# A change to a kernel

A Trainium2 kernel in raw Bass. Each change is traced through the code before it is run; then its result is given, and at the end why.

## The inputs

From the reference program:

~~~python
D_MODEL = 1024
BATCH = 1
SEQ = 256
DEPTH = 1
HEAD_DIM = 64
DSA_HEADS = 16
DSA_KV_DIM = 64
IDX_HEADS = 8
IDX_DIM = 32
DSA_TOPK = 256
NSA_HEADS = 16
NSA_KV_HEADS = 2
NSA_GROUP = NSA_HEADS // NSA_KV_HEADS
CMP_BLOCK = 32
CMP_STRIDE = 16
SEL_BLOCK = 64
SEL_TOPN = 4
WINDOW = 512
SSD_INNER = 2 * D_MODEL
SSD_HEAD_DIM = 64
SSD_HEADS = SSD_INNER // SSD_HEAD_DIM
SSD_GROUPS = 4
SSD_HPG = SSD_HEADS // SSD_GROUPS
SSD_STATE = 128
SSD_CONV_DIM = SSD_INNER + 2 * SSD_GROUPS * SSD_STATE
CONV_WIDTH = 4
SSD_CHUNK = 128
D_FF = 4 * D_MODEL
Q_BLOCK = 128
EPS = 1e-6
NEG = -1e30
IN_SPLITS = (DSA_HEADS * HEAD_DIM, DSA_KV_DIM, DSA_KV_DIM, IDX_HEADS * IDX_DIM, IDX_DIM, IDX_HEADS,
             NSA_HEADS * HEAD_DIM, 6 * NSA_KV_HEADS * HEAD_DIM, 3 * NSA_HEADS,
             SSD_INNER, SSD_CONV_DIM, SSD_HEADS, 3 * D_MODEL)
D_IN = sum(IN_SPLITS)
DEPTH_2 = 2
EPS_RMS = 1e-6
EPS_LN = 1e-5
W_CONV = D_MODEL
CONV_K = 31
W_POOL = D_MODEL
POOL_WINDOWS = (2, 4, 8, 16)
def setup_inputs(seed=0):
    out = dict(first_inputs(seed))
    for name, value in second_inputs(seed + 1).items():
        if name != "x":
            out[name + "_2"] = value
    return out
def setup_inputs(seed=0):
    import zlib
    import numpy as np
    out = dict(_drawn_inputs(seed))
    spreads = {}
    factors = {'dsa_q_norm': 8.0,
     'dsa_k_norm': 8.0,
     'nsa_q_norm': 8.0,
     'nsa_k_norm': 8.0,
     'nsa_cmp_pos': 8.0,
     'ssd_conv_b': 3.809,
     'ssd_d': 6.833,
     'ssd_norm_g': 5.202,
     'norm2_g': 3.207,
     'norm_even_2': 7.798,
     'conv_a_b_2': 61.642,
     'ln_a_g_2': 64.0,
     'ln_a_b_2': 64.0,
     'pool_b_2': 31.372,
     'pool_scale_2': 2.826,
     'norm_odd_2': 39.04,
     'conv_c_b_2': 36.08,
     'b_rg_2': 195.674,
     'b_ig_2': 64.0,
     'final_norm_2': 23.088}
    for name, (base, spread) in spreads.items():
        noise = np.random.default_rng([zlib.crc32(name.encode()), seed]).standard_normal(out[name].shape)
        drawn = base * np.exp(spread * noise) if base else spread * noise
        out[name] = jnp.asarray(drawn.astype(out[name].dtype))
    for name, factor in factors.items():
        out[name] = (out[name] * factor).astype(out[name].dtype)
    return out
~~~

## The kernel

This version passes the check below. Parts that the changes do not touch are left out, as marked.

~~~python
from contextlib import ExitStack
import concourse.bass as bass
from concourse import mybir
F32 = mybir.dt.float32
F32R = mybir.dt.float32r
ALU = mybir.AluOpType
ACT = mybir.ActivationFunctionType
AX = mybir.AxisListType
P = 128
S = 256
NT = S // P
D = 1024
KD = D // P
HD = 64
NEG = -1e30
MARK = -3e38
TOPK = 64
SCALE = HD ** -0.5
N_CMP = 15
SSD_H = 32
FFC = 4 * D // P
LRU_H = 12
CONV_K = 31
WINDOWS = (2, 4, 8, 16)
RING = 5
HIS = 3
AHEAD = 2
TOK = 408
TOK_IW, TOK_NG, TOK_DT, TOK_DV, TOK_VS, TOK_VW = 0, 8, 56, 88, 152, 280
COLUMNS = [("norm1", 8), ("dq_g", 1), ("dk_g", 1), ("nq_g", 1), ("nk_g", 3), ("cmp_pos", 64),
# ... lines 31 to 38 left out
NCOLS = _n
PHASES = [("iq", 2, 8), ("ik", 1, 8), ("dk", 1, 8), ("kc", 1, 8), ("vc", 1, 8), ("ks", 1, 8), ("kw", 1, 8),
          ("dq", 8, 8), ("nq", 8, 8), ("xbc", 24, 8), ("sz", 16, 8), ("mg", 24, 8),
          ("br_dsa", 8, 8), ("br_nsa", 8, 8), ("br_ssd", 8, 16),
          ("ff1", 32, 8), ("val_glu", 16, 8), ("b_val", 8, 8), ("b_gate", 8, 8),
          ("a_gate", 8, 8), ("pool", 8, 2), ("xr", 12, 8), ("gate", 12, 8)]
ON_VECTOR = {"br_dsa", "br_nsa", "br_ssd", "ff1", "xr"}
TOKENS = {"w_out": 4, "ff2": 16, "even_yb": 4, "even_ya": 4, "odd_out": 6}
TOKEN_TAG = {"w_out": "mix", "ff2": "ff", "even_yb": "yb", "even_ya": "ya", "odd_out": "ly"}
CLOSES = {1: "w_out", 2: "ff2", 3: "even_ya", 4: "odd_out"}
ON_POOL = {"ly": 9, "ya": 6}
TWICE = {"xbc", "sz", "a_gate", "b_gate", "gate", "pool"}
LATE_TAG = {"iq": "h0u", "ik": "h0u", "dk": "h0u", "kc": "h0u", "vc": "h0u", "ks": "h0u", "kw": "h0u", "val_glu": "h2u"}
HEAD = [("job", "iq", 0), ("job", "iq", 1), ("job", "ik", 0), ("job", "dk", 0), ("job", "kc", 0), ("job", "vc", 0),
        ("job", "ks", 0), ("job", "kw", 0)]
LATE = HEAD + [("job", "val_glu", j) for j in range(6)]
GAIN = {"h0u": "norm1", "y": "ssd_g", "h1": "norm2", "h2u": "even_g", "h3u": "odd_g"}
TURNED = {"h1": 1, "h2u": 2, "h3u": 3}
HF_ROUND = {0: 0, 2: 1, 3: 2}
PLAIN = {"b_val", "pool"}
XT, HH, HL, DQ, NQ, SZ, XB, MGA, MGB, XD = 0, 8, 16, 24, 32, 40, 56, 80, 88, 96
KCP, DK, KC, VC, KS, KW = 40, 44, 45, 46, 47, 48
WTOK, HF0 = 56, 69
WCMP = 80
RL, IDX = 96, 100
IQ, IKZ = 112, 114
XW, HST = 112, 116
HF = 116
FFH, FFL, FFR, FFS = 24, 56, 88, 92
UB, VA, TA, AC, GA, GB, BV, DP, YA, YB, YAL, YBL, SQ = 24, 33, 41, 49, 57, 65, 73, 82, 90, 98, 106, 33, 114
XC, U2, WG, H3L, GG, LA, W1, H3H, LYH, LYL = 24, 36, 48, 84, 60, 72, 96, 108, 36, 72
ARENA = 124
def opening(steps):
    out, at = [], 0
    for s in steps:
        if s[0] == "job":
            n = {name: k for name, _, k in PHASES}[s[1]]
            out += [s] * ((at + n + 7) // 8 - (at + 7) // 8)
            at += n
        elif s[0] == "tm" and s[4] == 0:
            assert at % 8 == 0
            out.append(s)
            at += 8
    assert at % 8 == 0
    return out
def schedule():
    out = []
    jobs = {name: [("job", name, i) for i in range(n)] for name, n, _ in PHASES}
    def token_parts(name):
        n = TOKENS[name]
        return [(u, t) for u in range(n) for t in range(NT)]
    def residual(q, tag=None):
        name, n = CLOSES[q], TOKENS[CLOSES[q]]
        for half in range(2):
            for u, t in token_parts(name):
                out.append(("tm", name, half, u, t))
                if half == 1 and u == 0 and tag:
                    out.append(("xt", q, 0, t))
                if half == 1 and (u, t) == (1, 0) and tag:
                    for c in range(4):
                        out.extend([("split", tag, c), ("lo", tag, c)])
                    if q > 1:
                        out.extend([("xcopy", q, 0), ("xcopy", q, 1)])
# ... lines 102 to 116 left out
        for c in range(4, 8):
            out.extend([("split", tag, c), ("lo", tag, c)])
        out.append(("sq", q, 1, 1))
        if q > 1:
# ... lines 121 to 124 left out
    for c in range(8):
        out += [("split", "h0u", c), ("lo", "h0u", c)]
    out += [("units", 1)] + [("nsq", 0, c) for c in range(8)] + [("halves",), ("fills", 1)]
    for n, job in enumerate(HEAD):
# ... lines 129 to 137 left out
        if n >= 4:
            out += [("split", "h0", 2 * n - 8), ("split", "h0", 2 * n - 7)]
    out += [("scale", HEAD[7])]
    out += [("ksq", 0), ("ksq", 1), ("tok", 0), ("qsq", 0), ("cmp_in", 1), ("qap", 0), ("ksq", 2),
# ... lines 142 to 145 left out
    for n, job in enumerate(jobs["dq"] + jobs["nq"]):
# ... lines 147 to 192 left out
    at = 0
    for n, job in enumerate(wide):
# ... lines 195 to 238 left out
    for n, job in enumerate(order):
# ... lines 240 to 332 left out
def psum_tenants(steps):
    turns = {"proj": [], "score": [], "turn": [], "pv": [], "mean": []}
    where = {}
    def add(group, key, readers):
        where[key] = (group, len(turns[group]))
        turns[group].append(readers)
    for s in steps:
        k = s[0]
        if k == "job":
            add("proj", s, "D" if s[1] in ON_VECTOR else "AD" if s[1] in TWICE or s[1] == "val_glu" and s[2] % 2 else "A")
        elif k == "tm" and s[3] == 0:
            add("proj", ("out", s[1], s[2], s[4]), "D")
        elif k == "xt" and s[3] == 0:
            for b in (2 * s[2], 2 * s[2] + 1):
# ... lines 347 to 349 left out
        elif k in ("tok", "cmp_mm", "idx", "st"):
            add("score", s, "A")
        elif k in ("sA", "pA", "cbt"):
# ... lines 353 to 358 left out
        elif k in ("vcmp", "pT", "sB", "btr"):
# ... lines 360 to 366 left out
        elif k in ("norm", "acum", "ynorm"):
# ... lines 368 to 371 left out
def program(nc, x_t, x_tok, w_stream, w_tok, w_cmp, w_rgi, cols, rows, g_rows, out):
    steps = schedule()
    where, turns = psum_tenants(steps)
    slots = {"proj": 3, "score": 2, "turn": 1, "pv": 1, "mean": 1}
    blocks, first, unit_at = {}, {}, {}
    at, milestone, used, filled_at = 0, 0, {}, {}
    for s in steps:
        if s[0] == "job":
# ... lines 380 to 386 left out
            at += n
            filled_at[s] = milestone
        elif s[0] == "tm":
            _, name, fh, u, t = s
            if t == 0:
                unit_at[name, fh, u] = at // 8
                at += 8
            milestone += 1
            used[unit_at[name, fh, u]] = milestone
            if u == TOKENS[name] - 1:
                filled_at["out", name, fh, t] = milestone
    n_units = at // 8
    assert at % 8 == 0 and w_stream.shape[0] == n_units
    with ExitStack() as ctx:
        def sb(name, shape):
            return ctx.enter_context(nc.sbuf_tensor(name, shape, F32))
        def psum(name, shape):
            return ctx.enter_context(nc.psum_tensor(name, shape, F32))
        sems = {}
        def sem(name):
            if name not in sems:
                sems[name] = ctx.enter_context(nc.semaphore(name))
            return sems[name]
        def under(name, shape, back):
            return nc.alloc_sbuf_tensor_at(name, shape, F32R, offset=nc.sbuf_base - back)
        arena = sb("arena", [P, ARENA, S])
        arena_r = [under(f"arena_r{c}", [P, 4, S], (ARENA - c) * S * 4) for c in range(0, ARENA, 4)]
        ring = sb("ring", [P, RING, 8, P])
        ring_lo = under("ring_lo", [P, RING, 8, P], RING * 8 * P * 4)
        ring_hi = ctx.enter_context(nc.sbuf_tensor("ring_hi", [P, HIS, 8, P], F32R))
        par = sb("par", [P, NCOLS])
        row = sb("row", [P, 2 * SSD_H])
        tok = sb("tok", [P, NT, TOK])
        sbuf_s = sb("sbuf_s", [P, 4, 512])
        sbuf_t = sb("sbuf_t", [P, 2, 512])
        th = sb("th", [P, 3, S])
        sqb = sb("sqb", [P, 2, S])
        root = sb("root", [P, 2, S])
        rinv = sb("rinv", [P, S])
        kk_d = sb("kk_d", [P, 2, S])
        kk_s = sb("kk_s", [P, 2, 2, S])
        kk_w = sb("kk_w", [P, 2, 2, S])
        kk_c = sb("kk_c", [P, 2, 2, 32])
        kcr = sb("kcr", [P, 2, 2, 32])
        vcl = sb("vcl", [P, 4, P])
        run = sb("run", [64, P])
        wide_a = sb("wide_a", [P, 512])
        pc = arena[:, RL:RL + 2, :].rearrange("p c s -> p (c s)").rearrange("p (h n) -> p h n", n=32)
        ec = arena[:, RL + 2, :].rearrange("p (h n) -> p h n", n=16)
        rq = sb("rq", [P, 64])
        nrq = sb("nrq", [P, 64])
        pct = arena[:, IQ:IQ + 4, :].rearrange("p (t c) s -> p t (c s)", t=NT)
# ... lines 439 to 456 left out
        dec = sb("dec", [P, 32])
        half = sb("half", [P, 188])
        lnst = sb("lnst", [P, 60])
        m8 = sb("m8", [P, 8])
        srow = sb("srow", [P, 4, 8])
        crow = row[:, 0:48].rearrange("p (r h) -> p r h", r=3)
        g_row = kk_s[:, :, :, :].rearrange("p t a s -> p (t a s)")
        diag = root[:, 0, :].rearrange("p (t n) -> p t n", t=NT)
        wtmp = kk_w[:, :, :, :].rearrange("p a b s -> p a (b s)")[:, :, 0:272]
        bank = {"proj": [psum(f"p_proj{i}", [P, 512]) for i in range(3)],
                "score": [psum(f"p_score{i}", [P, 512]) for i in range(2)],
                "turn": [psum("p_turn", [P, 512])]}
        bank["pv"] = [psum("p_pv", [P, 512])]
        bank["mean"] = [psum("p_mean", [P, 512])]
        xth = bank["mean"][0][:, 0:S]
        rin = bank["mean"][0][:, S:2 * S]
        filled = {g: sem(f"{g}_filled") for g in turns}
        gate_reads = [sum("D" in r for r in turns["proj"][:where[s][1] + 1]) for s in steps
                      if s[0] == "job" and s[1] in ("sz", "a_gate", "b_gate", "gate")]
        read = {(g, e): sem(f"{g}_read_{'act' if e == 'A' else 'dve'}") for g in turns for e in "AD"}
        w_in = [sem(f"w_in{i}") for i in range(RING)]
        def A(c, n=1):
            return arena[:, c, :] if n == 1 else arena[:, c:c + n, :]
        def R(c):
            return arena_r[c // 4][:, c % 4, :]
        def flat(c, n):
            return arena[:, c:c + n, :].rearrange("p c s -> p (c s)")
        wtok = flat(WTOK, 13)[:, 0:8 * TOK].rearrange("p (k n) -> p k n", k=8)
        wcmp = flat(WCMP, 8).rearrange("p (v m e) -> p v m e", v=2, m=16)
        kcp = flat(KCP, 4)[:, 0:2 * 32 * N_CMP].rearrange("p (v m g n) -> p v m g n", v=2, m=16, g=2)
        ikz = arena[:, IKZ:IKZ + 4, :]
        xd = [flat(XD + 8 * t, 8) for t in range(NT)]
        xw, hst = flat(XW, 4), flat(HST, 8)
        run_wide = [xw[:, 0:512], xw[:, 512:1024], wide_a[:, :]]
        run_d = nc.dram_tensor("run_d", (64, P), F32, kind="Internal").ap()
        ub = flat(UB, 9)[:, 0:8 * (S + 30)].rearrange("p (c s) -> p c s", c=8)
        wrgi = flat(WG, 12).rearrange("p (h m n) -> p h m n", h=12, m=2)
        bv = flat(BV, 9)[:, 0:8 * (S + 16)].rearrange("p (c s) -> p c s", c=8)
        def col(name, i=0):
            return par[:, AT[name] + i:AT[name] + i + 1]
        def gate_of(j):
            if j < 16:
                return A((MGA if j < 8 else MGB) + j % 8)
            return [kk_w[:, 0, 0, :], kk_w[:, 0, 1, :], kk_w[:, 1, 0, :], kk_w[:, 1, 1, :],
                    caus[:, 0, :], caus[:, 1, :], sqb[:, 1, :], root[:, 1, :]][j - 16]
        def ln_bank(b):
            return (bank["score"] + bank["turn"] + bank["pv"])[b]
        def ln_gate(c):
            return ln_bank(c % 4)[:, S * (c // 4):S * (c // 4) + S]
# ... lines 506 to 508 left out
        def lru_sum(h):
            at = (bank["turn"] + bank["pv"] + bank["score"])[h // 2 % 4]
            return at[:, S * (h % 2):S * (h % 2) + S]
        def slot(key):
            g, n = where[key]
            return bank[g][n % slots[g]][:, 0:256 if g == "mean" else 512]
        def turn(key):
            return where[key][1]
        def x_at(half, t):
            return sbuf_s[:, 2 * t + half, :]
        def turned(q, c):
            return slot(("xT", q, 2 * (c // 4) + c % 2))[:, S * (c // 2 % 2):S * (c // 2 % 2) + S]
        def stat(q, what, n=1, at=0):
            k = 8 * q + {"sum": 0, "mean": 4, "inv": 6}[what] + at
            return small[:, k:k + n]
        def out_at(half, t):
            return flat(HF + 4 * t + 2 * half, 2)
        def readers_done(eng, key):
            g, n = where[key]
            prev = n - slots[g]
            if prev >= 0:
                for e in turns[g][prev]:
                    eng.wait_ge(read[g, e], sum(e in r for r in turns[g][:prev + 1]))
        def was_read(eng, key, reader="A"):
            g, n = where[key]
            eng.wait_ge(read[g, reader], sum(reader in r for r in turns[g][:n + 1]))
        parts = {"h0u": (lambda c: A(XT + c), lambda c: R(DQ + c), lambda c: R(NQ + c), None, "G"),
                 "y": (lambda c: A(XB + c), lambda c: R(SZ + c), lambda c: R(XB + c), None, "G"),
                 "h1": (lambda c: turned(1, c), lambda c: R(XD + c), lambda c: R(XD + 8 + c), None, "G"),
                 "h2u": (lambda c: turned(2, c), lambda c: R(YA + c), lambda c: R(YAL + c), None, "G"),
                 "h3u": (lambda c: turned(3, c), lambda c: R(HH + c), lambda c: R(HL + c), None, "G"),
                 "h0": (lambda c: A(HF0 + c), lambda c: R(HH + c), lambda c: R(HL + c), "hf_ready", "P"),
                 "h2": (lambda c: A(HF + c), lambda c: R(HH + c), lambda c: R(HL + c), "hf_ready", "P"),
                 "h3": (lambda c: A(HF + c), lambda c: R(H3H + c), lambda c: R(H3L + c), "hf_ready", "P"),
                 "dsa": (lambda c: A(DQ + c), lambda c: R(HH + c), lambda c: R(DQ + c), None, "DP"),
                 "nsa": (lambda c: A(NQ + c), lambda c: R(HL + c), lambda c: R(NQ + c), None, "D"),
                 "mix": (lambda c: A(MGA + c), lambda c: R(HH + c), lambda c: R(HL + c), "mixf_ready", "P"),
                 "ff": (lambda c: A(FFS + c % 4), lambda c: R(FFH + c), lambda c: R(FFL + c), "ffs_ready", "D"),
                 "ya": (lambda c: A(SQ + c), lambda c: R(YA + c), lambda c: R(YAL + c), "yaf_ready", "P"),
                 "yb": (lambda c: A(GB + c), lambda c: R(YB + c), lambda c: R(YBL + c), "ybf_ready", "P"),
                 "ly": (lambda c: A(GG + c), lambda c: R(LYH + c), lambda c: R(LYL + c), "lyf_ready", "P")}
        def source_count(tag, c):
            return c + 1 + (8 * HF_ROUND[int(tag[1])] if tag[0] == "h" else 0)
# ... lines 552 to 557 left out
        def on_gpsimd(u):
            if unit_of[u] in ("br_dsa", "dq", "nq", "val_glu", "b_gate", "a_gate", "xr"):
                return True
            if unit_of[u] == "even_yb" and unit_half[u] == 0:
                return True
            if unit_of[u] == "iq":
                return hi_turn[u] == 1
            if unit_of[u] in ("xbc", "gate"):
                return hi_turn[u] % 3 > 0
            return hi_turn[u] % 2 == 0
# ... lines 568 to 571 left out
        def remainder(eng, u):
            eng.wait_ge(sem("w_hi_ready"), hi_turn[u])
            return eng.tensor_tensor(ring_lo[:, u % RING, :, :].rearrange("p k n -> p (k n)"),
                                     ring[:, u % RING, :, :].rearrange("p k n -> p (k n)"),
                                     ring_hi[:, hi_slot[u], :, :].rearrange("p k n -> p (k n)").bitcast(F32),
                                     ALU.subtract)
        def part_remainder(eng, tag, c):
            src, hi, lo, _, _ = parts[tag]
            eng.wait_ge(sem(f"hi_{tag}"), c + 1)
            return eng.tensor_tensor(lo(c), src(c), hi(c).bitcast(F32), ALU.subtract)
        qn = [(A(DK), S, 52), (A(KS), S, 54), (A(KW), S, 55),
              (kcr[:, 0, :, :].rearrange("p g n -> p (g n)"), 64, 53)]
        def soft(i):
            if i < 16:
                return i // 8, i % 8, kk_d[:, :, :], DQ, dmask, TOK_DV, None
            u, kind = (i - 16) // 2, (i - 16) % 2
            t, c = u // 8, u % 8
            g = c // 4
            kk = (kk_w if kind else kk_s)[:, g, :, :]
            return t, c, kk, NQ, caus, (TOK_VW if kind else TOK_VS) + 64 * g, kind + 1
        CONSTS, ZEROS, IKZ_ZEROS = 5 + 4 * 16, 21, 17
        SMALL_ZEROS = 14
        block = ctx.enter_context(nc.Block())
        @block.sync
        def _(sp_eng):
            sp_eng.dma_start(par[:, :], cols).then_inc(sem("par_in"), 16)
            for u in range(n_units):
# ... lines 599 to 604 left out
                if u >= RING:
                    sp_eng.wait_ge(filled["proj"], used[u - RING])
                if u == first["job", "br_ssd", 4] // 8:
                    sp_eng.wait_ge(sem("pv_done"), 64)
# ... lines 609 to 625 left out
            def note(semaphore):
                n = str(semaphore.name)
                counts[n] = counts.get(n, 0) + 1
                last[:] = [semaphore, counts[n]]
            def settle():
                if last:
                    pool.wait_ge(*last)
                    last.clear()
            def link(ins):
                ins.then_inc(sem("pool_chain"), 1)
                note(sem("pool_chain"))
                settle()
            n = [0]
            def const(ins):
                ins.then_inc(consts, 1)
                note(consts)
                n[0] += 1
# ... lines 643 to 736 left out
        def _(act):
            act.dma_start(row[:, :], rows).then_inc(sem("row_in"), 16)
            counts, last = {}, []
            def note(semaphore):
                n = str(semaphore.name)
                counts[n] = counts.get(n, 0) + 1
                last[:] = [semaphore, counts[n]]
            def settle():
                if last:
                    act.wait_ge(*last)
                    last.clear()
            def link(ins):
                ins.then_inc(sem("act_chain"), 1)
                note(sem("act_chain"))
                settle()
            def take(key):
                act.wait_ge(filled[where[key][0]], turn(key) + 1)
                return slot(key)
# ... lines 755 to 757 left out
            for s in steps:
# ... lines 759 to 785 left out
                elif k == "spread":
                    ps = take(("norm", s[1]))
                    act.activation(rinv[:, :], ps, ACT.Copy).then_inc(read["mean", "A"], 1); note(read["mean", "A"])
                elif k == "fin":
                    t = s[1]
# ... lines 791 to 798 left out
                elif k == "tok":
                    ps = take(s)
                    act.activation(tok[:, s[1], :], ps[:, 0:TOK], ACT.Copy).then_inc(read["score", "A"], 1); note(read["score", "A"])
                elif k == "softplus":
                    act.wait_ge(read["score", "A"], 2)
# ... lines 804 to 858 left out
                elif k == "pT":
                    act.activation(pct[:, s[1], :], take(s), ACT.Copy).then_inc(read["turn", "A"], 1)
                elif k == "sE":
                    i = s[1]
# ... lines 863 to 884 left out
                elif k == "xsilu":
                    j = s[1]
                    was_read(act, ("job", "xbc", j), "D")
                    if j >= 1:
                        act.wait_ge(sem("silu_done"), j)
                    act.activation(xth, A(XB + j), ACT.Tanh).then_inc(sem("xtanh"), 1); note(sem("xtanh"))
                elif k == "btr":
                    ps = take(s)
                    act.activation(bmt[:, :, :].rearrange("p g n -> p (g n)"), ps, ACT.Copy)\
                        .then_inc(read["turn", "A"], 1); note(read["turn", "A"])
                elif k == "st":
                    g = s[1]
                    ps = take(s)
                    act.activation(hst[:, 512 * g:512 * g + 512], ps, ACT.Copy).then_inc(read["score", "A"], 1); note(read["score", "A"])
                elif k == "spread_a":
                    i = s[1]
# ... lines 901 to 908 left out
                elif k == "uE":
# ... lines 910 to 913 left out
                    l = sbuf_s[:, i % 4, :]
                    act.wait_ge(sem("pv_done"), 48 + max(i - 3, 0))
                    for h in range(4):
                        n = 32 * t + 4 * hq + h
# ... lines 918 to 926 left out
                elif k == "wsplit":
                    u = s[1]
                    act.wait_ge(w_in[u % RING], 16 * (u // RING + 1))
                    if hi_before[u] is not None:
                        act.wait_ge(filled["proj"], used[hi_before[u]])
                    act.activation(ring_hi[:, hi_slot[u], :, :].rearrange("p k n -> p (k n)"),
                                   ring[:, u % RING, :, :].rearrange("p k n -> p (k n)"), ACT.Copy)\
                        .then_inc(sem("w_hi_ready"), 1); note(sem("w_hi_ready"))
                elif k == "split":
                    _, tag, c = s
                    src, hi, lo, ready, _ = parts[tag]
                    if tag == "h0u":
                        if c == 0:
# ... lines 940 to 942 left out
                    elif tag == "y":
                        was_read(act, ("uB", 8 + c // 2), "D")
                    elif tag in ("dsa", "nsa"):
                        was_read(act, ("sC", 15 if tag == "dsa" else 47))
                        was_read(act, ("job", "mg", 23))
                    elif tag in TURNED:
# ... lines 949 to 958 left out
                    if tag in GAIN:
                        ins = act.activation(hi(c), src(c), ACT.Identity, scale=col(GAIN[tag], c))
                    else:
                        ins = act.activation(hi(c), src(c), ACT.Copy)
                    ins.then_inc(sem(f"hi_{tag}"), 1); note(sem(f"hi_{tag}"))
                elif k == "ynorm":
# ... lines 965 to 974 left out
                    for t in range(NT):
                        ins = act.activation(A(AC + 2 * b + t), ln_bank(b)[:, S * t:S * t + S], ACT.Identity,
                                             bias=ln_shift[:, t:t + 1], scale=ln_rs[:, t:t + 1])
                    ins.then_inc(sem("lz_act"), 1); note(sem("lz_act"))
                elif k == "lnout":
                    c = s[1]
                    act.wait_ge(sem("lb_done"), 2 if c < 2 else 4)
                    if c >= 4:
                        act.wait_ge(sem("yaf_ready"), c - 3)
                    act.activation(A(AC + c), ln_gate(c), ACT.Identity, bias=half[:, 172 + c:173 + c], scale=half[:, c:c + 1])
                    act.activation(ln_gate(c), ln_gate(c), ACT.Tanh, bias=half[:, 8 + c:9 + c], scale=half[:, 180 + c:181 + c])\
                        .then_inc(sem("ln_tanh"), 1); note(sem("ln_tanh"))
                elif k == "uroot":
                    h = s[1]
                    act.wait_ge(sem("u_ready"), h + 1)
                    act.activation(A(U2 + h), A(U2 + h), ACT.Sqrt).then_inc(sem("usqrt"), 1); note(sem("usqrt"))
                elif k == "ysq":
                    c = s[1]
                    was_read(act, ("uB", 8 + c // 2), "D")
                    if c == 0:
                        act.wait_ge(read["proj", "D"], gate_reads[15])
                    if c >= 3:
                        act.wait_ge(sem("ysum_done"), c - 2)
                    act.activation(th[:, c % 3, :], A(XB + c), ACT.Square).then_inc(sem("ysq_ready"), 1); note(sem("ysq_ready"))
                elif k == "ffsq":
                    j = s[1]
                    was_read(act, ("job", "ff1", j), "D")
                    if j >= 4:
                        act.wait_ge(sem("lo_ff"), j - 3)
                    act.activation(A(FFS + j % 4), A(FFR + j % 4), ACT.Square).then_inc(sem("ffs_ready"), 1); note(sem("ffs_ready"))
                elif k == "nsq":
                    _, q, c = s
                    act.wait_ge(sem(f"x_in{c - c % 2}"), 16)
                    act.activation(A(HF0 + c), A(XT + c), ACT.Square).then_inc(sem("sq_ready"), 1); note(sem("sq_ready"))
                elif k == "ebias":
                    c = s[1]
                    if c == 2:
                        act.wait_ge(sem("lo_h2u"), 8)
                    was_read(act, ("job", "val_glu", 2 * c + 1), "D")
                    sums = (bank["score"] + bank["turn"] + bank["pv"])[c // 2]
                    act.activation(sums[:, S * (c % 2):S * (c % 2) + S], ub[:, c, 0:S], ACT.Identity,
                                   bias=col("even_cb", c), scale=col("even_cw", CONV_K * c))\
                        .then_inc(sem("ebias_done"), 1); note(sem("ebias_done"))
                elif k == "wcopy":
                    m = s[1]
                    was_read(act, ("rgi", 11 if m >= 2 else 2 * m + 1), "D")
                    if m == 0:
                        act.wait_ge(sem("lo_h3u"), 8)
                    if m < 2:
                        act.wait_ge(sem("yaf_ready"), 8)
                    if m >= 4:
                        act.wait_ge(sem("lyf_ready"), 2 * m - 6)
                    at = (bank["turn"] + bank["pv"] + bank["score"])[m % 4]
                    act.activation(at.rearrange("p (h s) -> p h s", h=2), A(W1 + 2 * m, 2), ACT.Copy)\
                        .then_inc(sem("w1_copied"), 1); note(sem("w1_copied"))
                elif k == "rgi":
# ... lines 1031 to 1041 left out
                elif k == "job" and s[1] not in ON_VECTOR:
# ... lines 1043 to 1045 left out
                    else:
                        act.wait_ge(filled["proj"], filled_at[s])
                    ps = slot(s)[:, 0:S]
                    done = read["proj", "A"]
                    if name == "pool":
                        act.activation(ps, ps, ACT.Identity, bias=half[:, 56 + j:57 + j],
                                       scale=col("pool_s", j)).then_inc(done, 1); note(done)
                    elif name == "iq":
                        act.activation(A(IQ + j), ps, ACT.Copy).then_inc(done, 1); note(done)
                    elif name == "ik":
                        act.wait_ge(sem("zeros"), IKZ_ZEROS)
                        for a in range(4):
                            ins = act.activation(ikz[32 * a:32 * a + 32, a, :], ps[32 * a:32 * a + 32, :], ACT.Copy)
                        ins.then_inc(done, 1); note(done)
                    elif name in ("dk", "kc", "vc", "ks", "kw"):
                        to = {"dk": DK, "kc": KC, "vc": VC, "ks": KS, "kw": KW}[name]
                        act.activation(A(to), ps, ACT.Copy).then_inc(done, 1); note(done)
                    elif name in ("dq", "nq"):
                        n = j if name == "dq" else 8 + j
                        act.activation(A((DQ if name == "dq" else NQ) + j), ps, ACT.Copy)
                        if n >= 2:
                            act.wait_ge(sem("qm_done"), n - 1)
                        act.activation(sqb[:, n % 2, :], ps, ACT.Square).then_inc(done, 1); note(done)
                    elif name == "xbc":
                        act.activation(A(XB + j), ps, ACT.Identity, scale=half[:, 64 + 4 * j + 3:65 + 4 * j + 3],
                                       bias=col("ssd_cb", j)).then_inc(done, 1); note(done)
                    elif name == "mg":
# ... lines 1073 to 1075 left out
                    elif name == "val_glu":
                        c = j // 2
                        if j % 2 == 0:
                            act.activation(A(VA + c), ps, ACT.Copy, scale=0.5).then_inc(done, 1); note(done)
                        else:
                            act.activation(ps, ps, ACT.Tanh, scale=0.5).then_inc(done, 1); note(done)
                    elif name == "b_val":
                        if j == 0:
                            act.wait_ge(sem("pads_ready"), 2)
                        act.activation(A(DP + j), ps, ACT.Copy)
                        act.activation(bv[:, j, 16:16 + S], ps, ACT.Copy, scale=1.0 / WINDOWS[j // 2]).then_inc(done, 1); note(done)
                    elif name in ("sz", "a_gate", "b_gate", "gate"):
                        b = ths[0]
                        ths[0] += 1
                        if b >= 3:
                            act.wait_ge(read["proj", "D"], gate_reads[b - 3])
                        act.activation(th[:, b % 3, :], ps, ACT.Tanh, scale=0.5).then_inc(done, 1); note(done)
        @block.vector
        def _(dve):
            counts, last = {}, []
            def note(semaphore):
                n = str(semaphore.name)
                counts[n] = counts.get(n, 0) + 1
                last[:] = [semaphore, counts[n]]
            def settle():
                if last:
                    dve.wait_ge(*last)
                    last.clear()
            def link(ins):
                ins.then_inc(sem("dve_chain"), 1)
                note(sem("dve_chain"))
                settle()
            def pair(ins):
                ins.then_inc(sem("dve_chain"), 1)
                note(sem("dve_chain"))
                dve.wait_ge(sem("dve_chain"), counts[str(sem("dve_chain").name)] - 1)
            def take(key):
                dve.wait_ge(filled[where[key][0]], turn(key) + 1)
                return slot(key)
            zeros = [0]
            def fill(ap, value):
                dve.memset(ap, value).then_inc(sem("zeros"), 1)
                note(sem("zeros"))
                zeros[0] += 1
# ... lines 1120 to 1136 left out
            for s in steps:
# ... lines 1138 to 1140 left out
                if k == "res":
                    _, name, fh, t = s
                    key = ("out", name, fh, t)
                    dve.wait_ge(filled["proj"], filled_at[key])
                    if name == "w_out":
                        dve.wait_ge(sem("xtok_in"), 16)
# ... lines 1147 to 1149 left out
                    else:
                        ins = dve.tensor_tensor(x_at(fh, t), x_at(fh, t), slot(key), ALU.add)
                    ins.then_inc(read["proj", "D"], 1); note(read["proj", "D"])
                elif k == "stat":
                    q = s[1]
# ... lines 1155 to 1208 left out
                elif k == "hf":
# ... lines 1210 to 1213 left out
                        dve.wait_ge(sem("par_in"), 16)
                    else:
                        was_read(dve, ("xT", q, 2 * (c // 4) + c % 2))
                    g = {0: "norm1", 2: "even_g", 3: "odd_g"}[q]
                    dve.scalar_tensor_tensor(out=A((HF0 if q == 0 else HF) + c), in0=A(XT + c), scalar=col(g, c),
                                             in1=rin, op0=ALU.mult, op1=ALU.mult)\
                        .then_inc(sem("hf_ready"), 1); note(sem("hf_ready"))
                elif k == "lo":
                    _, tag, c = s
                    src, hi, lo, _, _ = parts[tag]
                    dve.wait_ge(sem(f"hi_{tag}"), c + 1)
                    if tag == "y":
                        dve.wait_ge(sem("ysq_ready"), c + 1)
                    dve.scalar_tensor_tensor(out=lo(c), in0=src(c), scalar=col(GAIN[tag], c),
                                             in1=hi(c).bitcast(F32), op0=ALU.mult, op1=ALU.subtract)\
                        .then_inc(sem(f"lo_{tag}"), 1); note(sem(f"lo_{tag}"))
                elif k == "scale":
                    job = s[1]
                    dve.wait_ge(filled["proj"], filled_at[job])
                    ps = slot(job)[:, 0:S]
                    dve.tensor_tensor(ps, ps, rinv[:, :], ALU.mult).then_inc(sem("scaled"), 1); note(sem("scaled"))
                elif k == "ffr":
                    j = s[1]
                    job = ("job", "ff1", j)
                    dve.wait_ge(filled["proj"], filled_at[job])
                    if j >= 4:
                        dve.wait_ge(sem("ffs_ready"), j - 3)
                    dve.tensor_scalar(A(FFR + j % 4), slot(job)[:, 0:S], 0.0, None, ALU.max)\
                        .then_inc(read["proj", "D"], 1); note(read["proj", "D"])
                elif k == "mgr":
                    j = s[1]
                    dve.wait_ge(sem("mg_ready"), 17 + j)
                    link(dve.tensor_tensor(gate_of(16 + j), gate_of(16 + j), rin, ALU.mult))
                elif k == "wsplit" and not on_gpsimd(s[1]):
                    remainder(dve, s[1]).then_inc(sem("w_lo_dve"), 1); note(sem("w_lo_dve"))
                elif k == "split" and (parts[s[1]][4] == "D" or s[1] == "dsa" and s[2] % 2 == 0
                                        or s[2] >= ON_POOL.get(s[1], 99)):
                    done = sem(f"lo_{s[1]}_dve") if s[1] in ON_POOL else sem(f"lo_{s[1]}")
                    part_remainder(dve, s[1], s[2]).then_inc(done, 1)
                    note(done)
                elif k == "fills":
                    for tile in ((ikz, kk_d, kk_s), (kk_w, kk_c, kcr, vcl))[s[1]]:
                        fill(tile if tile is ikz else tile[:], 0.0)
                    assert zeros[0] == (IKZ_ZEROS, ZEROS)[s[1]]
                elif k == "softplus":
                    dve.wait_ge(sem("zeros"), ZEROS)
                    was_read(dve, ("tok", 1))
                    dve.wait_ge(sem("row_in"), 16)
                    for t in range(NT):
                        dve.tensor_tensor(sp[:, 0, 32 * t:32 * t + 32], tok[:, t, TOK_DT:TOK_DT + 32], row[:, 0:32],
                                          ALU.add)
                    link(dve.tensor_scalar(sp[:, 0, 64:76], par[:, AT["lam"]:AT["lam"] + 12], -1.0, None, ALU.mult))
                    dve.scalar_tensor_tensor(out=sp[:, 1, :], in0=sp[:, 0, :], scalar=-1.0, in1=sp[:, 0, :],
                                             op0=ALU.mult, op1=ALU.max)\
                        .then_inc(sem("abs_ready"), 1); note(sem("abs_ready"))
                    dve.wait_ge(sem("gate_tanh"), 1)
# ... lines 1270 to 1281 left out
                    link(dve.scalar_tensor_tensor(out=acc, in0=acc, scalar=1.0, in1=y, op0=ALU.add, op1=ALU.mult))
                    link(dve.tensor_scalar(y, sp[:, 0, :], 0.0, None, ALU.max))
                    link(dve.scalar_tensor_tensor(out=sp[:, 5, :], in0=acc, scalar=2.0, in1=y,
                                                  op0=ALU.mult, op1=ALU.add))
# ... lines 1286 to 1424 left out
                elif k in ("xconv", "oconv"):
# ... lines 1426 to 1431 left out
                    else:
                        dve.wait_ge(filled["proj"], filled_at[job])
                        link(dve.tensor_tensor(ps[:, 0:S], ps[:, 0:S], rinv[:, :], ALU.mult))
                        link(dve.tensor_scalar(dst, ps[:, 0:S], col("odd_cw", 4 * j + 3), col("odd_cb", j),
                                               ALU.mult, ALU.add))
                    for tap in range(3):
# ... lines 1438 to 1441 left out
                        if tap < 2:
                            link(ins)
                    ins.then_inc(read["proj", "D"], 1); note(read["proj", "D"])
                elif k == "xsilu":
                    j = s[1]
# ... lines 1447 to 1463 left out
                elif k == "uB":
# ... lines 1465 to 1468 left out
                    if i == 0:
                        dve.wait_ge(read["proj", "D"], gate_reads[15])
                    for cc in range(2):
                        c = 2 * hq + cc
# ... lines 1473 to 1484 left out
                elif k == "ubm":
# ... lines 1486 to 1490 left out
                    dve.scalar_tensor_tensor(out=ub[:, c, 30:30 + S], in0=slot(job)[:, 0:S], scalar=1.0, in1=A(VA + c),
                                             op0=ALU.add, op1=ALU.mult).then_inc(read["proj", "D"], 1); note(read["proj", "D"])
                elif k == "econv":
                    c, eighth = s[1] // 8 * 2, s[1] % 8
# ... lines 1495 to 1556 left out
                elif k == "scanout":
                    h = s[1]
                    dve.wait_ge(read["proj", "D"], gate_reads[32 + h])
                    dve.scalar_tensor_tensor(out=A(GG + h), in0=lru_sum(h), scalar=0.25, in1=A(GG + h),
                                             op0=ALU.mult, op1=ALU.mult)\
# ... lines 1562 to 1568 left out
                elif k == "job" and s[1] in ("sz", "a_gate", "b_gate") or k == "gact":
# ... lines 1570 to 1577 left out
                    dve.scalar_tensor_tensor(out=A(to), in0=th[:, b % 3, :], scalar=1.0, in1=slot(s)[:, 0:S],
                                             op0=ALU.add, op1=ALU.mult).then_inc(read["proj", "D"], 1)
                    note(read["proj", "D"])
                elif k == "job" and s[1] == "pool":
                    j = s[2]
                    was_read(dve, s)
                    dve.scalar_tensor_tensor(out=A(GB + j), in0=slot(s)[:, 0:S], scalar=0.5, in1=A(GB + j),
                                             op0=ALU.mult, op1=ALU.mult)\
                        .then_inc(read["proj", "D"], 1); note(read["proj", "D"])
                elif k == "job" and s[1] in ON_VECTOR and s[1] not in ("ff1", "xr"):
                    _, name, j = s
                    dve.wait_ge(filled["proj"], filled_at[s])
                    ps = slot(s)[:, 0:S]
                    done = read["proj", "D"]
# ... lines 1592 to 1605 left out
        def _(pe):
            pe.wait_ge(sem("zeros"), SMALL_ZEROS)
            seen = set()
            for s in steps:
# ... lines 1610 to 1643 left out
                elif k == "tm":
# ... lines 1645 to 1651 left out
                    for m in range(2):
# ... lines 1653 to 1663 left out
                        mm = pe.matmul(slot(key), hi, w_lo, start=False, stop=(c == n - 1))
                    mm.then_inc(filled["proj"], 1)
                elif k == "tok":
                    t = s[1]
# ... lines 1668 to 1862 left out
                elif k == "job":
                    _, name, j = s
                    n, b0 = blocks[s], first[s]
                    readers_done(pe, s)
                    tag = {"br_dsa": "dsa", "br_nsa": "nsa", "br_ssd": "y", "ff1": "h1", "val_glu": "h2", "b_val": "h2",
                           "b_gate": "h2", "a_gate": "h2", "xr": "h3u", "gate": "h3"}.get(name, "h0")
                    if s in LATE:
                        tag = LATE_TAG[name]
# ... lines 1871 to 1876 left out
                    elif name == "pool":
                        pe.wait_ge(sem("dp_ready"), 2 * (j // 2) + 2)
                        rhs = [A(DP + 2 * (j // 2)), A(DP + 2 * (j // 2) + 1)]
                    else:
                        rhs = [(parts[tag][1](c), parts[tag][2](c)) for c in range(n)]
                    for c in range(n):
                        b = b0 + c
                        u = b // 8
                        if name in PLAIN:
                            if b % 8 == 0:
                                pe.wait_ge(w_in[u % RING], 16 * (u // RING + 1))
                            mm = pe.matmul(slot(s)[:, 0:S], ring[:, u % RING, b % 8, :], rhs[c],
                                           start=(c == 0), stop=(c == n - 1))
                        else:
                            if fresh and tag == "dsa":
                                pe.wait_ge(sem("lo_dsa_pool" if c % 2 else "lo_dsa"), c // 2 + 1)
                            elif fresh and c >= ON_POOL.get(tag, 99):
                                pe.wait_ge(sem(f"lo_{tag}_dve"), c - ON_POOL[tag] + 1)
                            elif fresh:
                                pe.wait_ge(sem(f"lo_{tag}"), c + 1)
                            if b % 8 == 0:
                                pe.wait_ge(sem("w_lo_pool" if on_gpsimd(u) else "w_lo_dve"), lo_turn[u])
                            w_hi, w_lo = ring_hi[:, hi_slot[u], b % 8, :], ring_lo[:, u % RING, b % 8, :]
                            hi, lo = rhs[c]
                            pe.matmul(slot(s)[:, 0:S], w_hi, hi, start=(c == 0), stop=False)
                            pe.matmul(slot(s)[:, 0:S], w_hi, lo, start=False, stop=False)
                            mm = pe.matmul(slot(s)[:, 0:S], w_lo, hi, start=False, stop=(c == n - 1))
                        if b % 8 == 7 or c == n - 1:
                            mm.then_inc(filled["proj"], 1)
def kernel(**inputs):
    import numpy as np
    import concourse.bacc as bacc
    from concourse.bass_utils import run_bass_kernel_spmd
    a = {k: np.asarray(v) for k, v in inputs.items()}
    w = a["w_in"][0]
    cuts = np.cumsum([0, 1024, 64, 64, 256, 32, 8, 1024, 768, 48, 2048, 3072, 32, 3072])
    (dq, dk, dv, iq, ik, iw, nq, nkv, ng, sz, xbc, dt, mg) = [w[:, cuts[i]:cuts[i + 1]] for i in range(13)]
    kc, vc, ks, vs, kw, vw = [nkv[:, 128 * i:128 * i + 128] for i in range(6)]
    def tiles(m):
        K, N = m.shape
        return m.reshape(K // 128, 128, N // 128, 128).transpose(2, 0, 1, 3)
    even = a["w_in_even_2"][0]
    val, glu, a_gate, b_val, b_gate = [even[:, 1024 * i:1024 * i + 1024] for i in range(5)]
    odd = a["w_in_odd_2"][0]
    weights = {
        "iq": tiles(iq), "ik": tiles(np.concatenate([ik] * 4, axis=1)), "dk": tiles(np.concatenate([dk, dk], axis=1)),
        "kc": tiles(kc), "vc": tiles(vc), "ks": tiles(ks), "kw": tiles(kw), "dq": tiles(dq), "nq": tiles(nq),
        "xbc": tiles(xbc), "sz": tiles(sz), "mg": tiles(mg),
        "br_dsa": tiles(a["w_br_dsa"][0]), "br_nsa": tiles(a["w_br_nsa"][0]), "br_ssd": tiles(a["w_br_ssd"][0]),
        "ff1": tiles(a["w_ff1"][0]),
        "val_glu": np.stack([tiles(val), tiles(glu)], axis=1).reshape(16, 8, 128, 128),
        "b_val": tiles(b_val), "b_gate": tiles(b_gate), "a_gate": tiles(a_gate),
# ... lines 1929 to 1946 left out
    def chunks(v):
        return v.reshape(-1, 128).T
    def twice(v):
        return np.concatenate([v, v]).reshape(128, 1)
# ... lines 1951 to 1974 left out
    aps = [nc.dram_tensor(k, v.shape, mybir.dt.from_np(v.dtype), kind="ExternalInput").ap() for k, v in arrays.items()]
    out = nc.dram_tensor("out_t", (128, 2, 1024), F32, kind="ExternalOutput").ap()
# ... lines 1977 to 1981 left out
~~~

## The check

Each version is built for the chip and then run in the instruction-level simulator with its race detector on. The run must end, and the outputs must be finite and agree with the reference within bounds. A version can fail by a data race, a semaphore race, a deadlock, NaN or inf, wrong values, a read of memory that it has not written, or a refusal by the build. The simulator fills memory that was never written with NaN and refuses most reads of bytes that still belong to an earlier tile. The race detector takes semaphore waits and drains, with what follows from them, as order. Queue order serves between TensorE's matmuls and transposes, except in the row-tile case below; on another engine it does not order a compute instruction's write after an earlier compute instruction's read, whatever the distance. It also counts as data races, when nothing orders them, two engines on one PSUM bank and 32-partition quadrant, reads included; two matmuls from different row tiles of one tiling mode into one bank and quadrant; and two Pool instructions in which different Q7 cores both read or both write the same 16 partitions, the cores being counted from each operand's start partition. A wait on an engine's compute instruction covers its earlier compute instructions. Most reads of SBUF or PSUM bytes last written under another tensor's name are refused, padding included.

## Change 1, to the kernel above

~~~diff
--- before.py
+++ after.py
@@ -68,6 +68,9 @@
 UB, VA, TA, AC, GA, GB, BV, DP, YA, YB, YAL, YBL, SQ = 24, 33, 41, 49, 57, 65, 73, 82, 90, 98, 106, 33, 114
 XC, U2, WG, H3L, GG, LA, W1, H3H, LYH, LYL = 24, 36, 48, 84, 60, 72, 96, 108, 36, 72
 ARENA = 124
+BESIDE = {"ff1"}
+PAIR = {"h1": (XD, XD + 8), "h0": (HH, HL)}
+R_TILES = [(0, 8), (8, 16)] + [(c, 4) for c in range(24, 96, 4)] + [(96, 16)] + [(c, 4) for c in range(112, ARENA, 4)]
 def opening(steps):
     out, at = [], 0
     for s in steps:
@@ -410,7 +413,7 @@
         def under(name, shape, back):
             return nc.alloc_sbuf_tensor_at(name, shape, F32R, offset=nc.sbuf_base - back)
         arena = sb("arena", [P, ARENA, S])
-        arena_r = [under(f"arena_r{c}", [P, 4, S], (ARENA - c) * S * 4) for c in range(0, ARENA, 4)]
+        arena_r = {c: under(f"arena_r{c}", [P, n, S], (ARENA - c) * S * 4) for c, n in R_TILES}
         ring = sb("ring", [P, RING, 8, P])
         ring_lo = under("ring_lo", [P, RING, 8, P], RING * 8 * P * 4)
         ring_hi = ctx.enter_context(nc.sbuf_tensor("ring_hi", [P, HIS, 8, P], F32R))
@@ -478,7 +481,12 @@
         def A(c, n=1):
             return arena[:, c, :] if n == 1 else arena[:, c:c + n, :]
         def R(c):
-            return arena_r[c // 4][:, c % 4, :]
+            at = max(a for a, _ in R_TILES if a <= c)
+            return arena_r[at][:, c - at, :]
+        def both(tag, c):
+            a, b = PAIR[tag]
+            at = max(t for t, _ in R_TILES if t <= a)
+            return arena_r[at][:, a + c - at:b + c - at + 1:b - a, :]
         def flat(c, n):
             return arena[:, c:c + n, :].rearrange("p c s -> p (c s)")
         wtok = flat(WTOK, 13)[:, 0:8 * TOK].rearrange("p (k n) -> p k n", k=8)
@@ -996,12 +1004,14 @@
                     if c >= 3:
                         act.wait_ge(sem("ysum_done"), c - 2)
                     act.activation(th[:, c % 3, :], A(XB + c), ACT.Square).then_inc(sem("ysq_ready"), 1); note(sem("ysq_ready"))
-                elif k == "ffsq":
+                elif k == "ffr":
                     j = s[1]
-                    was_read(act, ("job", "ff1", j), "D")
+                    job = ("job", "ff1", j)
+                    act.wait_ge(filled["proj"], filled_at[job])
                     if j >= 4:
-                        act.wait_ge(sem("lo_ff"), j - 3)
-                    act.activation(A(FFS + j % 4), A(FFR + j % 4), ACT.Square).then_inc(sem("ffs_ready"), 1); note(sem("ffs_ready"))
+                        act.wait_ge(sem("ffs_ready"), j - 3)
+                    act.activation(A(FFR + j % 4), slot(job)[:, S:2 * S], ACT.Copy)\
+                        .then_inc(sem("ffr_ready"), 1); note(sem("ffr_ready"))
                 elif k == "nsq":
                     _, q, c = s
                     act.wait_ge(sem(f"x_in{c - c % 2}"), 16)
@@ -1235,11 +1245,16 @@
                 elif k == "ffr":
                     j = s[1]
                     job = ("job", "ff1", j)
-                    dve.wait_ge(filled["proj"], filled_at[job])
+                    dve.wait_ge(sem("ffr_ready"), j + 1)
+                    dve.tensor_tensor(A(FFR + j % 4), A(FFR + j % 4), slot(job)[:, 0:S], ALU.add)\
+                        .then_inc(read["proj", "D"], 1); note(read["proj", "D"])
+                elif k == "ffsq":
+                    j = s[1]
+                    was_read(dve, ("job", "ff1", j), "D")
                     if j >= 4:
-                        dve.wait_ge(sem("ffs_ready"), j - 3)
-                    dve.tensor_scalar(A(FFR + j % 4), slot(job)[:, 0:S], 0.0, None, ALU.max)\
-                        .then_inc(read["proj", "D"], 1); note(read["proj", "D"])
+                        dve.wait_ge(sem("lo_ff"), j - 3)
+                    dve.scalar_tensor_tensor(out=A(FFS + j % 4), in0=A(FFR + j % 4), scalar=0.0, in1=A(FFR + j % 4),
+                                             op0=ALU.max, op1=ALU.mult).then_inc(sem("ffs_ready"), 1); note(sem("ffs_ready"))
                 elif k == "mgr":
                     j = s[1]
                     dve.wait_ge(sem("mg_ready"), 17 + j)
@@ -1898,8 +1913,12 @@
                                 pe.wait_ge(sem("w_lo_pool" if on_gpsimd(u) else "w_lo_dve"), lo_turn[u])
                             w_hi, w_lo = ring_hi[:, hi_slot[u], b % 8, :], ring_lo[:, u % RING, b % 8, :]
                             hi, lo = rhs[c]
-                            pe.matmul(slot(s)[:, 0:S], w_hi, hi, start=(c == 0), stop=False)
-                            pe.matmul(slot(s)[:, 0:S], w_hi, lo, start=False, stop=False)
+                            if name in BESIDE:
+                                pe.matmul(slot(s).rearrange("p (a s) -> p a s", a=2), w_hi, both(tag, c),
+                                          start=(c == 0), stop=False)
+                            else:
+                                pe.matmul(slot(s)[:, 0:S], w_hi, hi, start=(c == 0), stop=False)
+                                pe.matmul(slot(s)[:, 0:S], w_hi, lo, start=False, stop=False)
                             mm = pe.matmul(slot(s)[:, 0:S], w_lo, hi, start=False, stop=(c == n - 1))
                         if b % 8 == 7 or c == n - 1:
                             mm.then_inc(filled["proj"], 1)
~~~

### Trace

1. The diff, hunk by hunk.
- Hunk 1 adds `BESIDE = {"ff1"}`, `PAIR` (h1 at chunks 96 and 104) and `R_TILES`: F32R tiles 0..7, 8..23, fours from 24 to 95, 96..111, fours from 112 to 123.
- Hunk 2 makes `arena_r` a dict over `R_TILES`, same offset formula.
- Hunk 3 rewrites `R(c)` and adds `both(tag, c)`.
- Hunk 4, ScalarE: step `ffsq` is removed; step `ffr` copies PSUM columns 256..511 of the ff1 slot to `A(FFR + j % 4)`; it waits on `filled["proj"]` and `ffs_ready` and increments the new `ffr_ready`.
- Hunk 5, VectorE: `ffr` adds columns 0..255 into `A(FFR + j % 4)`; `ffsq` writes `A(FFS + j % 4)` and increments `ffs_ready`.
- Hunk 6, TensorE: for ff1 the two `w_hi` matmuls become one with a 512-column output.

2. Tiles and `R`. `under` aliases the arena, so no space is added. `R(96)` gives tile 96 index 0, `R(111)` index 15, `R(16)` tile 8 index 8, `R(112)` tile 112 index 0: the same bytes as before. Does a reader meet bytes under a different name than the writer used? Matmul operands written through `R` are read through `R` or `both`, and both resolve to the same dict entry. The groups hit by the merge (HH/HL 8..23, XD 96..111, YA 90..97, YB 98..105, YAL 106..113, H3H 108..115) all reach the tiles through the lambdas in `parts`. Direct uses of `arena_r` in the left-out lines cannot be checked.

3. `both("h1", c)`: a = 96, b = 104, at = 96, slice `c : c + 9 : 8`. For c = 0 it selects 0 and 8; for c = 7 it is `7:16:8`, selecting 7 and 15, inside the 16-chunk tile. These are `R(XD + c)` and `R(XD + 8 + c)`, hi then lo. The step is 8 × 256 = 2048 elements, below the 16-bit limit of 32768 and inside the partition's row of 4096. The lo half is read at the same place in the loop as before, behind the unchanged `lo_{tag}` wait. All 32 ff1 jobs use tag `h1`, since none is in `LATE`.

4. The wide matmul. Output is 2 × 256 fp32, exactly one 2 KiB bank, contiguous; the moving operand is 512 columns, the maximum. At c = 0 `start=True` clears the bank's bits and writes all 512 columns: w_hi·hi left, w_hi·lo right. The following `w_lo` matmul with `start=False` finds the bits set on columns 0..255 and adds. Trips c = 1..7 add to both halves. The `stop` flag sits only on the left-half matmul; the Trainium skill, PSUM — Partial Sum Buffer, states that the last flag has no observable effect on hardware and that matmuls complete in program order. So the increment of `filled["proj"]` on the last `mm` also covers the wide matmul issued before it. Left plus right equals the old three-term sum.

5. PSUM readers of an ff1 bank. `psum_tenants` still lists ff1 as "D" because it stays in `ON_VECTOR`, yet ScalarE now reads the bank. Can the two engines collide, or TensorE refill early? ScalarE waits `filled["proj"] >= filled_at[job]`, reads, and increments `ffr_ready` to j + 1. VectorE waits `ffr_ready >= j + 1` before its read, so the reads are serial, and the wait carries the fill with it. VectorE's add increments `read["proj", "D"]` once per job as before, and `readers_done` for job j + 3 waits on that count, which follows ScalarE's copy through `ffr_ready`. The chain is closed, and `gate_reads` counts are unchanged.

6. The FFR ring, chunks 88..91. Copy j writes 88 + j % 4. For j = 4 it waits `ffs_ready >= 1`, now incremented by VectorE's `ffsq` 0, the last reader of chunk 88; j = 17 waits 14, which is `ffsq` 13, chunk 89; j = 31 waits 28, `ffsq` 27, chunk 91. On VectorE, `ffsq` j reads what its own add wrote, and `was_read(dve, ("job", "ff1", j), "D")` waits on that add's increment. The read-after-write is ordered by a semaphore.

7. First writes, j = 0..3. The writer of chunks 88..91 moves from VectorE to ScalarE, and that of 92..95 from ScalarE to VectorE. Earlier tenants are MGB gates (88..95, read by the branch jobs) . Copy 0 waits on the fill of ff1 job 0, which follows `lo_h1`, a VectorE instruction after the w_out residual; a wait on it covers VectorE's earlier reads of the gates. TensorE's w_out matmuls waited on the mix parts, so the mix producers come before too. `ffsq` 0 follows add 0, copy 0 and ScalarE's earlier work through `ffr_ready`. No earlier access is left loose in the printed lines.

8. The FFS ring, chunks 92..95. `ffsq` j overwrites chunk 92 + j % 4 after `lo_ff >= j - 3`. `part_remainder` for part j − 4 waits `hi_ff >= j - 3`, so ScalarE's split read precedes it, and the remainder's own read is the incrementing instruction. For j = 31 the value is 28, part 27. The split on ScalarE reads FFS behind `ffs_ready`; that wait is in left-out lines 949 to 958, with `"ffs_ready"` named in `parts["ff"]` and `source_count` giving c + 1. The count per job is still one.

9. Deadlock. GpSimd, ScalarE, VectorE and TensorE walk one `steps` list; the order of `ffr`, `ffsq` and `split` is in left-out lines. In the old code VectorE's `ffr` j waited on `ffsq` j − 4, ScalarE's `ffsq` j waited on `ffr` j and on split j − 4. Each new wait points to the same step or to one of those: copy j to `ffsq` j − 4, add j to copy j, `ffsq` j to add j and remainder j − 4. Two of them are now same-engine waits, which hang if `ffsq` j is listed before `ffr` j or before split j − 4. In the old code `ffsq` j and split j − 4 both ran on ScalarE, so split j − 4 must be listed earlier, or `lo_ff` could never arrive. `ffsq` j before `ffr` j is not excluded by the printed lines, though the consumer order makes it unlikely. One more edge: ScalarE now blocks at `ffr` j on job j's fill, which needs `wsplit` of unit j from ScalarE. VectorE formerly blocked at the same step and also serves `wsplit` remainders for the non-GpSimd units, so `wsplit` j is listed earlier at least for those, and the look-ahead `AHEAD` applies to all ff1 units.

10. Values and operands. With x the sum, `ffsq` computes max(x, 0) · x, equal to relu(x)², possibly −0.0 for negative x, which is harmless. The add has one PSUM input and an in-place SBUF operand; `ffsq` has two SBUF inputs both starting at partition 0. The copy is fp32 PSUM to SBUF. Rounding changes by the order of the fp32 sum.

11. Weighing. No fault follows from the printed lines. The riskiest new access is ScalarE's read of columns 256..511 of a bank whose tenant list names only VectorE; `dve.wait_ge(sem("ffr_ready"), j + 1)` closes it against both VectorE's read and the refill. Residual doubt lies in the unseen step order and the strided float32r operand. The version should pass.

Verdict before the run: it passes the check (chance of passing: 80 in 100).

### Result

The version passed the check. It also gave the right result on a Trainium2 chip.

## Why change 1 passed

A near version read memory that it had not written, or went out of bounds:

~~~text
RuntimeError: Attempt to read data for sbuf tensor arena_w_80 (id: 38) accessed memory that's potentially conflicting with
  - arena_r96_73 (line 413, 
~~~

From that version to this one:

~~~diff
--- before.py
+++ after.py
@@ -70,5 +70,6 @@
 ARENA = 124
 BESIDE = {"ff1"}
-PAIR = {"h1": (XD, XD + 8), "h0": (HH, HL), "dsa": (HH, DQ), "nsa": (HL, NQ), "y": (SZ, XB)}
+PAIR = {"h1": (XD, XD + 8), "h0": (HH, HL)}
+R_TILES = [(0, 8), (8, 16)] + [(c, 4) for c in range(24, 96, 4)] + [(96, 16)] + [(c, 4) for c in range(112, ARENA, 4)]
 def opening(steps):
     out, at = [], 0
@@ -413,6 +414,5 @@
             return nc.alloc_sbuf_tensor_at(name, shape, F32R, offset=nc.sbuf_base - back)
         arena = sb("arena", [P, ARENA, S])
-        arena_r = [under(f"arena_r{c}", [P, 4, S], (ARENA - c) * S * 4) for c in range(0, ARENA, 4)]
-        arena_w = under("arena_w", [P, ARENA, S], ARENA * S * 4)
+        arena_r = {c: under(f"arena_r{c}", [P, n, S], (ARENA - c) * S * 4) for c, n in R_TILES}
         ring = sb("ring", [P, RING, 8, P])
         ring_lo = under("ring_lo", [P, RING, 8, P], RING * 8 * P * 4)
@@ -482,5 +482,10 @@
             return arena[:, c, :] if n == 1 else arena[:, c:c + n, :]
         def R(c):
-            return arena_r[c // 4][:, c % 4, :]
+            at = max(a for a, _ in R_TILES if a <= c)
+            return arena_r[at][:, c - at, :]
+        def both(tag, c):
+            a, b = PAIR[tag]
+            at = max(t for t, _ in R_TILES if t <= a)
+            return arena_r[at][:, a + c - at:b + c - at + 1:b - a, :]
         def flat(c, n):
             return arena[:, c:c + n, :].rearrange("p c s -> p (c s)")
@@ -1910,7 +1915,5 @@
                             hi, lo = rhs[c]
                             if name in BESIDE:
-                                first_part, second = PAIR[tag]
-                                pe.matmul(slot(s).rearrange("p (a s) -> p a s", a=2), w_hi,
-                                          arena_w[:, first_part + c:second + c + 1:second - first_part, :],
+                                pe.matmul(slot(s).rearrange("p (a s) -> p a s", a=2), w_hi, both(tag, c),
                                           start=(c == 0), stop=False)
                             else:
~~~

The weak point was the tensor name under which the wide ff1 matmul reads its moving operand. The rule comes from the check and shows in the message: most reads of bytes last written under another tensor's name are refused.

The `h1` parts are written through `R(XD + c)` and `R(XD + 8 + c)`. The near version kept four-chunk tiles, so chunks 96 to 99 were written as `arena_r96`, and it read both halves through a second alias, `arena_w[:, first_part + c:second + c + 1:second - first_part, :]`. The message names that pair of tensors, `arena_w_80` against `arena_r96_73`; the reader is likely this matmul, whose first trip touches chunks 96 and 104.

This version puts `(96, 16)` in `R_TILES`, so chunks 96 to 111 are one tensor. `R` and `both` each pick `arena_r[96]`, and `both("h1", 7)` slices `7:16:8`, indices 7 and 15, inside it. Writer and reader share a name. The old kernel needed no such tile, since each of its ff1 matmuls read one chunk through `R`. Both aliases cover the same bytes, so the near version is likely harmless on a chip (not run).

The second risk, ScalarE reading a bank whose tenant list names only VectorE, is closed by `dve.wait_ge(sem("ffr_ready"), j + 1)`. The chip run of this version gave the right result.

The trace in hindsight. Steps 2 and 3 decided it: `R` and `both` resolve to one dict entry, which is the line the near version lacked. Step 11 ranked the PSUM read riskiest and did not return to the naming.

Step 2 (left-out uses of `arena_r`), step 8 (the split's wait on `ffs_ready`) and step 9 (order of `ffr`, `ffsq`, `split`, `wsplit`) rested on left-out lines; step 7 assumed the unprinted waits of the `tm` matmuls on the mix parts. The simulator pass settles the step order and those waits. The build and the chip run settle the strided float32r operand with 512 columns.

To carry over. When two operands are merged into one strided access over aliased SBUF tensors, check that a single tensor spans both parts and that the writers of those bytes use that same tensor's name.
